# A change to a kernel

A Trainium2 kernel in Tile. Each change is traced through the code before it is run; then its result is given, and at the end why.

## The inputs

From the reference program:

~~~python
D_MODEL = 1024
BATCH = 1
SEQ = 1024
DEPTH = 1
MIX_WIDTH = D_MODEL
N_MIXERS = 4
GROUP_WIDTH = MIX_WIDTH // N_MIXERS
ATT_HEADS = 4
ATT_VDIM = GROUP_WIDTH // ATT_HEADS
ATT_QK = ATT_VDIM // 2
Q_BLOCK = 128
CONV_WIDTH = 31
CONV_GROUPS = 4
FNET_GROUPS = 4
SGU_CHUNK = 128
SGU_GROUPS = 4
D_FF = 4 * D_MODEL
EPS = 1e-6
A_COLS = 3 * GROUP_WIDTH
B_COLS = 2 * GROUP_WIDTH
C_COLS = GROUP_WIDTH
D_COLS = 2 * GROUP_WIDTH
IN_COLS = A_COLS + B_COLS + C_COLS + D_COLS
kernel_name = "hybrid_parallel_mixer_encoder"
_first_inputs = setup_inputs
_narrow_inputs = setup_inputs
~~~

The reference program's inputs, by name, type and shape:

~~~text
x: float32 [1, 1024, 1024]
norm1_g: float32 [1, 1024]
w_in: float32 [1, 1024, 2048]
lam_q1: float32 [1, 32]
lam_k1: float32 [1, 32]
lam_q2: float32 [1, 32]
lam_k2: float32 [1, 32]
subln_g: float32 [1, 64]
conv_dw_w: float32 [1, 31, 256]
conv_dw_b: float32 [1, 256]
conv_ln_g: float32 [1, 256]
conv_ln_b: float32 [1, 256]
conv_pw_w: float32 [1, 256, 256]
conv_pw_b: float32 [1, 256]
fnet_w: float32 [1, 4, 64, 64]
fnet_b: float32 [1, 256]
sgu_ln_g: float32 [1, 256]
sgu_ln_b: float32 [1, 256]
sgu_w: float32 [1, 4, 128, 128]
sgu_b: float32 [1, 4, 128]
w_out: float32 [1, 1024, 1024]
norm2_g: float32 [1, 1024]
w_up: float32 [1, 1024, 4096]
w_down: float32 [1, 4096, 1024]
final_g: float32 [1024]
~~~

## The kernel

This version passes the check below.

~~~python
import math
from contextlib import ExitStack
import numpy as np
import concourse.bass as bass
import concourse.tile as tile
from concourse import mybir
from concourse.masks import make_identity
F32 = mybir.dt.float32
F32R = mybir.dt.float32r
BF16 = mybir.dt.bfloat16
AF = mybir.ActivationFunctionType
ALU = mybir.AluOpType
AX = mybir.AxisListType
PSUM = bass.MemoryType.PSUM
DRAM = bass.MemoryType.DRAM
P = 128
S = 1024
D = 1024
NB = 8
HEADS = 4
TAPS = 31
PAD = 15
DFF = 4096
EPS = 1e-6
SCALE = 32 ** -0.5
LAM_INIT = 0.8 - 0.6 * math.exp(-0.3 * 0)
HALF = math.sqrt(0.5)
NVEC = 77
class Trunk:
    def __init__(self, ctx, tc, io):
        self.tc, self.nc, self.io = tc, tc.nc, io
        self.sb = ctx.enter_context(tc.tile_pool(name="sb", bufs=1))
        self.ps = ctx.enter_context(tc.tile_pool(name="ps", bufs=1, space=PSUM))
        self.dr = ctx.enter_context(tc.tile_pool(name="dr", bufs=1, space=DRAM))
        self.n = 0
        self.turn = 0
        self.wturn = 0
        self.shared = False
        self.ticks = 0
        self.side = {}
        self.fillers = []
    def t(self, tag, shape, dt=F32, bufs=1):
        self.n += 1
        return self.sb.tile(shape, dt, tag=tag, name=f"{tag}_{self.n}", bufs=bufs)
    def big(self):
        self.n += 1
        return self.ps.tile([P, 1024], F32, tag="big", name=f"big_{self.n}", bufs=2)
    def sm(self, tag="tr"):
        self.n += 1
        return self.ps.tile([P, 512], F32, tag=tag, name=f"{tag}_{self.n}", bufs=2 if tag == "tr" else 1)
    def bank(self, tags):
        self.turn += 1
        return self.sm(tags[self.turn % len(tags)])
    def small(self, w, bufs=8):
        return self.t(f"c{w}", [P, w], F32, bufs=bufs)
    def at(self, tick, *fns):
        self.side.setdefault(tick, []).extend(fns)
    def tick(self):
        for f in self.side.pop(self.ticks, []):
            f()
        self.ticks += 1
    def fill(self, n=1):
        for _ in range(n):
            if self.fillers:
                self.fillers.pop(0)()
    def mm(self, *a, **k):
        self.tc.keep_in_program_order(self.nc.tensor.matmul(*a, **k))
    def tr(self, out, in_):
        self.tc.keep_in_program_order(self.nc.tensor.transpose(out, in_, self.ident))
    def split(self, src, hi, lo, eng=None):
        self.nc.scalar.copy(hi, src)
        (eng or self.nc.vector).tensor_tensor(lo, src, hi.bitcast(F32), op=ALU.subtract)
    def mm3(self, out, lh, ll, rh, rl, start, stop):
        self.mm(out, lh, rh, start=start, stop=False)
        self.mm(out, lh, rl, start=False, stop=False)
        self.mm(out, ll, rh, start=False, stop=stop)
    def power(self, out, in_, w):
        self.nc.gpsimd.tensor_tensor(out, in_, self.mhalf[:, :w], op=ALU.pow)
    def rstd_of(self, ss, n, w=1):
        v = self.small(w)
        self.nc.vector.tensor_scalar(v, ss, 1.0 / n, EPS, op0=ALU.mult, op1=ALU.add)
        r = self.small(w)
        self.power(r, v, w)
        return r
    def biased(self, src, b, hi, lo):
        self.nc.scalar.activation(hi, src, AF.Identity, bias=b)
        self.nc.vector.scalar_tensor_tensor(lo, src, b, hi.bitcast(F32), op0=ALU.add, op1=ALU.subtract)
    def wslots(self):
        if not self.shared:
            self.wturn ^= 1
        return [f"W{4 * self.wturn + x}" for x in range(4)]
    def weights(self, dram, j):
        slots = self.wslots()
        w = []
        for h in range(2):
            hi = self.t(slots[h], [P, 4, 256], F32R)
            lo = self.t(slots[2 + h], [P, 4, 256], F32R)
            st = self.t("stg", [P, 4, 256], F32, bufs=3)
            self.nc.sync.dma_start(st, dram[j, :, 4 * h:4 * h + 4, :])
            self.split(st, hi, lo, self.nc.gpsimd)
            w += [(hi[:, k, :], lo[:, k, :]) for k in range(4)]
        return w
    def constants(self):
        nc, io = self.nc, self.io
        self.ident = self.t("ident", [P, P])
        make_identity(nc, self.ident)
        self.mhalf = self.t("mhalf", [P, 32])
        nc.vector.memset(self.mhalf, -0.5)
        self.vec = self.t("vec", [P, NVEC])
        nc.sync.dma_start(self.vec, io["vec"])
        self.identb = self.t("identb", [P, P], BF16)
        nc.vector.tensor_copy(self.identb, self.ident)
        self.fold = self.t("fold", [P, 64])
        nc.vector.tensor_copy(self.fold[0:64], self.ident[0:64, 0:64])
        nc.vector.tensor_copy(self.fold[64:128], self.ident[64:128, 64:128])
        self.diag = self.t("diag", [P, HEADS, P], BF16)
        nc.gpsimd.dma_start(self.diag, io["diag"])
        v = self.vec
        self.dw_w = [v[:, 0:31], v[:, 31:62]]
        self.dw_b = [v[:, 62 + i:63 + i] for i in range(2)]
        self.ln_g = [v[:, 64 + i:65 + i] for i in range(2)]
        self.ln_b = [v[:, 66 + i:67 + i] for i in range(2)]
        self.pw_b = [v[:, 68 + i:69 + i] for i in range(2)]
        self.fn_b = [v[:, 70 + i:71 + i] for i in range(2)]
        self.subln = v[:, 72:73]
        self.sgu_b = [v[:, 73 + i:74 + i] for i in range(4)]
        self.qst = self.dr.tile([8, 112, S], F32, name="qst", tag="qst")
        self.kst = self.dr.tile([8, 112, S], F32, name="kst", tag="kst")
        self.vst = self.dr.tile([HEADS, P, NB, P], F32, name="vst", tag="vst")
    def bias_rows(self):
        for m in range(8):
            self.nc.sync.dma_start(self.qst[m, 96:112, :], self.io["qbias"][m // 2])
            self.nc.sync.dma_start(self.kst[m, 96:112, :], self.io["kbias"])
    def lam(self):
        nc, io = self.nc, self.io
        lv = self.t("lamv", [P, 4, 32])
        nc.sync.dma_start(lv, io["lamv"].partition_broadcast(P))
        nc.vector.tensor_tensor(lv[:, 0:2, :], lv[:, 0:2, :], lv[:, 2:4, :], op=ALU.mult)
        d = self.small(2)
        nc.vector.tensor_reduce(d, lv[:, 0:2, :], axis=AX.X, op=ALU.add)
        e = self.small(2)
        nc.scalar.activation(e, d, AF.Exp)
        self.neglam = self.t("neglam", [P, 1])
        nc.vector.tensor_scalar(self.neglam, e[:, 1:2], -LAM_INIT, None, op0=ALU.add)
        nc.vector.tensor_tensor(self.neglam, self.neglam, e[:, 0:1], op=ALU.subtract)
    def norm(self, xt, xn, gain):
        nc = self.nc
        ss = self.small(1)
        nc.scalar.activation(xn, xt, AF.Square, accum_out=ss)
        r = self.rstd_of(ss, D)
        nc.vector.scalar_tensor_tensor(xn, xt, r, gain, op0=ALU.mult, op1=ALU.mult)
    def transpose_in(self, xn, tb, ks, banks):
        ts = slice(tb * P, (tb + len(xn)) * P)
        for k in ks:
            pt = self.bank(banks)
            for i, x in enumerate(xn):
                self.tr(pt[:, i * P:(i + 1) * P], x[:, k * P:(k + 1) * P])
            self.split(pt[:, :len(xn) * P], self.xh[k][:, ts], self.xl[k][:, ts])
    def columns(self):
        w = self.ahead
        if self.groups:
            self.ahead = self.weights(self.io["w_in"], self.groups.pop(0))
        return w
    def cols_transposed(self, w, j):
        out = self.big()
        cs = slice(j * P, j * P + P)
        for h in range(2):
            ts = slice(512 * h, 512 * h + 512)
            for k in range(8):
                self.mm3(out[:, ts], w[k][0][:, cs], w[k][1][:, cs], self.xh[k][:, ts], self.xl[k][:, ts], k == 0, k == 7)
                if k % 4 == 3:
                    self.tick()
        return out
    def cols_tokens(self, w, tb):
        out = self.sm()[:, 0:256]
        ts = slice(tb * P, tb * P + P)
        for k in range(8):
            self.mm3(out, self.xh[k][:, ts], self.xl[k][:, ts], w[k][0], w[k][1], k == 0, k == 7)
        return out
    def phase_x(self):
        nc, io = self.nc, self.io
        self.xh = [self.t(f"X{k}", [P, S], F32R) for k in range(8)]
        self.xl = [self.t(f"X{8 + k}", [P, S], F32R) for k in range(8)]
        gain = self.t("gain", [P, D])
        nc.sync.dma_start(gain, io["norm1_g"].partition_broadcast(P))
        xt = [self.t(f"T{tb}", [P, D]) for tb in range(NB)]
        xn = [self.t(f"T{8 + tb}", [P, D]) for tb in range(NB)]
        for tb in range(NB):
            nc.sync.dma_start(xt[tb], io["x"][tb * P:(tb + 1) * P, :])
        banks = ("av", "fl")
        for g in (0, 2, 4, 6):
            for tb in range(g, g + 2):
                self.norm(xt[tb], xn[tb], gain)
            self.transpose_in(xn[g:g + 2], g, range(8), banks)
            if g == 2:
                self.mixer_d_start()
            if g >= 2:
                for tb in (g - 2, g - 1):
                    self.mixer_d_v(tb)
        for tb in (6, 7):
            self.mixer_d_v(tb)
    def mixer_d_start(self):
        nc, io = self.nc, self.io
        self.sgugb = self.t("stg", [P, 2, 256], F32, bufs=3)
        nc.sync.dma_start(self.sgugb, io["sgu_gb"].partition_broadcast(P))
        self.dw = self.columns()
        self.dv = [self.t(f"T{17 + h}", [P, 4, 256]) for h in range(2)]
        self.vh = [self.t(("T19", "T20")[h], [P, 4, 256], F32R) for h in range(2)]
        self.vl = [self.t(f"T{16 - 16 * h}", [P, 4, 256], F32R) for h in range(2)]
    def mixer_d_v(self, tb):
        nc, gb = self.nc, self.sgugb
        pt = self.cols_tokens(self.dw, tb)
        self.tick()
        vt = self.dv[tb // 4][:, tb % 4, :]
        nc.scalar.copy(vt, pt)
        st6 = self.small(6)
        nc.vector.bn_stats(st6, vt)
        mv = self.small(2)
        nc.vector.bn_aggr(mv, st6)
        var = self.small(1)
        nc.vector.tensor_scalar(var, mv[:, 1:2], EPS, None, op0=ALU.add)
        r = self.small(1)
        self.power(r, var, 1)
        nc.vector.tensor_scalar(vt, vt, mv[:, 0:1], r, op0=ALU.subtract, op1=ALU.mult)
        nc.gpsimd.tensor_tensor(vt, vt, gb[:, 0, :], op=ALU.mult)
        nc.gpsimd.tensor_tensor(vt, vt, gb[:, 1, :], op=ALU.add)
        self.split(vt, self.vh[tb // 4][:, tb % 4, :], self.vl[tb // 4][:, tb % 4, :])
    def mixer_d_u(self):
        w = self.columns()
        self.u = [self.t(f"T{7 + h}", [P, 4, 256]) for h in range(2)]
        for tb in range(NB):
            pt = self.cols_tokens(w, tb)
            self.nc.scalar.copy(self.u[tb // 4][:, tb % 4, :], pt)
            self.tick()
    def mixer_d_load(self):
        nc, io = self.nc, self.io
        self.sguw = self.t("T15", [P, 2, 4, P], F32R)
        st = self.t("stg", [P, 4, P], F32, bufs=3)
        nc.sync.dma_start(st, io["sgu_wT"])
        self.split(st, self.sguw[:, 0], self.sguw[:, 1])
    def mixer_d_gate(self, g):
        nc = self.nc
        pt = self.bank(("av", "fl"))
        ps = pt.rearrange("p (n c) -> p n c", n=8)
        gs = slice(64 * g, 64 * g + 64)
        for h in range(2):
            self.mm3(ps[:, 4 * h:4 * h + 4, :], self.sguw[:, 0, g, :], self.sguw[:, 1, g, :],
                     self.vh[h][:, :, gs], self.vl[h][:, :, gs], True, True)
        for h in range(2):
            ug = self.u[h][:, :, gs]
            nc.vector.scalar_tensor_tensor(ug, ps[:, 4 * h:4 * h + 4, :], self.sgu_b[g], ug, op0=ALU.add, op1=ALU.mult)
    def mixer_d_out(self, c, h):
        if c == h == 0:
            tags = ["T17", "T18", "T5", "T6"]
            self.yd = [[self.t(tags[2 * i + x], [P, S], F32R) for x in range(2)] for i in range(2)]
        pt = self.bank(("av", "fl"))
        for i in range(4):
            self.tr(pt[:, i * P:(i + 1) * P], self.u[h][:, i, c * P:(c + 1) * P])
        ts = slice(512 * h, 512 * h + 512)
        self.split(pt, self.yd[c][0][:, ts], self.yd[c][1][:, ts])
    def mixer_b_cols(self):
        nc = self.nc
        w = self.columns()
        sig = [self.t(f"T{13 + c}", [P, S]) for c in range(2)]
        for c in range(2):
            g = self.cols_transposed(w, c)
            nc.scalar.activation(sig[c], g, AF.Sigmoid)
        w = self.columns()
        self.z, self.acc = [], []
        for c in range(2):
            z = self.t(f"T{1 + c}", [P, S + 2 * PAD])
            nc.gpsimd.memset(z[:, 0:PAD], 0.0)
            nc.gpsimd.memset(z[:, PAD + S:], 0.0)
            a = self.cols_transposed(w, c)
            nc.vector.tensor_tensor(z[:, PAD:PAD + S], a, sig[c], op=ALU.mult)
            self.z.append(z)
    def conv_tap(self, c, j):
        nc, z = self.nc, self.z[c]
        if j == 0:
            self.acc.append(self.t(f"T{3 + c}", [P, S]))
            nc.vector.tensor_scalar(self.acc[c], z[:, 0:S], self.dw_w[c][:, 0:1], self.dw_b[c], op0=ALU.mult, op1=ALU.add)
        else:
            nc.vector.scalar_tensor_tensor(self.acc[c], z[:, j:j + S], self.dw_w[c][:, j:j + 1], self.acc[c],
                                           op0=ALU.mult, op1=ALU.add)
    def mixer_b_load(self):
        nc, io = self.nc, self.io
        self.pw = self.t("T1", [P, 2, 2, 256], F32R)
        st = self.t("stg", [P, 2, 256], F32, bufs=3)
        nc.sync.dma_start(st, io["conv_pw_w"])
        self.split(st, self.pw[:, 0], self.pw[:, 1])
    def mixer_b_norm(self, q):
        nc = self.nc
        if q == 0:
            self.xc = [self.t(("T0", "T16")[h], [P, 4, 256]) for h in range(2)]
            self.sq = self.t("T2", [P, 2, 2, 256])
        pt = self.sm("av")
        for i in range(2):
            for c in range(2):
                tb = 2 * q + i
                self.tr(pt[:, (2 * i + c) * P:(2 * i + c + 1) * P], self.acc[c][:, tb * P:(tb + 1) * P])
        pv = pt.rearrange("p (n c) -> p n c", c=64)
        mu = self.small(8)
        nc.vector.tensor_reduce(mu, pv, axis=AX.X, op=ALU.add)
        nc.vector.tensor_scalar(mu, mu, 1.0 / 64, None, op0=ALU.mult)
        x = self.xc[q // 2][:, 2 * (q % 2):2 * (q % 2) + 2, :].rearrange("p i (g c) -> p (i g) c", c=64)
        nc.vector.tensor_tensor(x, pv, mu.unsqueeze(2).broadcast_to([P, 8, 64]), op=ALU.subtract)
        s2 = self.sq[:, q % 2].rearrange("p i (g c) -> p (i g) c", c=64)
        nc.scalar.activation(s2, x, AF.Square)
        var = self.small(8)
        nc.vector.tensor_reduce(var, s2, axis=AX.X, op=ALU.add)
        rs = self.rstd_of(var, 64, 8)
        nc.vector.tensor_tensor(x, x, rs.unsqueeze(2).broadcast_to([P, 8, 64]), op=ALU.mult)
    def mixer_b_silu(self, c, h):
        nc = self.nc
        if c == h == 0:
            self.zh = [self.t(f"T{12 + i}", [P, S], F32R) for i in range(2)]
            self.zl = [self.t(f"T{3 + i}", [P, S], F32R) for i in range(2)]
        pt = self.bank(("av", "fl"))
        for i in range(4):
            self.tr(pt[:, i * P:(i + 1) * P], self.xc[h][:, i, c * P:(c + 1) * P])
        z2 = self.sq.rearrange("p a b c -> p (a b c)")[:, 512 * (c % 2):512 * (c % 2) + 512]
        nc.scalar.activation(z2, pt, AF.Silu, bias=self.ln_b[c], scale=self.ln_g[c])
        ts = slice(512 * h, 512 * h + 512)
        self.split(z2, self.zh[c][:, ts], self.zl[c][:, ts])
    def mixer_b_out(self, c, h):
        if c == h == 0:
            tags = ["T7", "T8", "T9", "T10"]
            self.yb = [[self.t(tags[2 * i + x], [P, S], F32R) for x in range(2)] for i in range(2)]
        pt = self.sm("fl")
        ts = slice(512 * h, 512 * h + 512)
        cs = slice(c * P, c * P + P)
        for k in range(2):
            self.mm3(pt, self.pw[:, 0, k, cs], self.pw[:, 1, k, cs], self.zh[k][:, ts], self.zl[k][:, ts], k == 0, k == 1)
        self.biased(pt, self.pw_b[c], self.yb[c][0][:, ts], self.yb[c][1][:, ts])
    def qk_cols(self, which):
        nc = self.nc
        w = self.columns()
        dst = (self.qst, self.kst)[which]
        for j in range(2):
            ps = self.cols_transposed(w, j)
            hi = self.t("stg", [P, S], F32R, bufs=3)
            lo = self.t("stg", [P, S], F32R, bufs=3)
            if which == 0:
                nc.scalar.activation(hi, ps, AF.Copy, scale=SCALE)
                nc.vector.scalar_tensor_tensor(lo, ps, SCALE, hi.bitcast(F32), op0=ALU.mult, op1=ALU.subtract)
                rows = (hi, hi, lo)
            else:
                self.split(ps, hi, lo)
                rows = (hi, lo, hi)
            for m in range(4):
                for r in range(3):
                    nc.sync.dma_start(dst[4 * j + m, 32 * r:32 * r + 32, :], rows[r][32 * m:32 * m + 32, :].bitcast(F32))
    def v_cols(self):
        nc = self.nc
        w = self.columns()
        for tb in range(NB):
            pt = self.cols_tokens(w, tb)
            vv = self.t("avs", [P, HEADS, P], F32R, bufs=2)
            src = pt.rearrange("p (h c) -> p h c", h=HEADS)
            self.split(src, vv[:, :, 0:64], vv[:, :, 64:128])
            nc.sync.dma_start(self.vst[:, :, tb, :].rearrange("h p x -> p h x"), vv.bitcast(F32))
            self.tick()
    def mixer_c_cols(self):
        w = self.columns()
        tags = ["T9", "T10", "T11", "T12"]
        self.ct = [[self.t(tags[2 * c + x], [P, S], F32R) for x in range(2)] for c in range(2)]
        for c in range(2):
            ps = self.cols_transposed(w, c)
            self.split(ps, self.ct[c][0], self.ct[c][1])
    def mixer_c_load(self):
        nc, io = self.nc, self.io
        self.fc = self.t("T14", [P, 2, P], F32R)
        nc.gpsimd.dma_start(self.fc, io["dft_ch"])
        self.nyq = self.t("nyq", [P, 2], F32R)
        nc.gpsimd.dma_start(self.nyq, io["nyq"])
    def mixer_c_channels(self, q):
        if q == 0:
            self.x1 = [self.t(("T13", "T0")[h], [P, 4, 256]) for h in range(2)]
        pt = self.sm("fl")
        for i in range(2):
            ts = slice((2 * q + i) * P, (2 * q + i + 1) * P)
            for c in range(2):
                self.mm3(pt[:, 256 * i + c * P:256 * i + (c + 1) * P], self.ct[c][0][:, ts], self.ct[c][1][:, ts],
                         self.fc[:, 0, :], self.fc[:, 1, :], True, True)
        self.nc.scalar.copy(self.x1[q // 2][:, 2 * (q % 2):2 * (q % 2) + 2, :], pt.rearrange("p (i c) -> p i c", i=2))
    def mixer_c_eight(self):
        nc, io = self.nc, self.io
        tt, stt = nc.vector.tensor_tensor, nc.vector.scalar_tensor_tensor
        x1 = self.x1
        sa = self.t("T9", [P, 4, 256])
        da = self.t("T10", [P, 4, 256])
        tt(sa, x1[0], x1[1], op=ALU.add)
        tt(da, x1[0], x1[1], op=ALU.subtract)
        em = self.t("T14", [P, 4, 256])
        c0 = self.t("T7", [P, 4, 256])
        c1 = self.t("T8", [P, 4, 256])
        tt(em[:, 0:2, :], sa[:, 0:2, :], sa[:, 2:4, :], op=ALU.add)
        tt(c0[:, 2:4, :], sa[:, 0:2, :], sa[:, 2:4, :], op=ALU.subtract)
        tt(c0[:, 0, :], em[:, 0, :], em[:, 1, :], op=ALU.add)
        tt(c0[:, 1, :], em[:, 0, :], em[:, 1, :], op=ALU.subtract)
        self.csh = [self.t(x, [P, 4, 256], F32R) for x in ("T11", "T12")]
        self.csl = [self.t(x, [P, 4, 256], F32R) for x in ("T13", "T0")]
        self.split(c0, self.csh[0], self.csl[0])
        tt(em[:, 2, :], da[:, 1, :], da[:, 3, :], op=ALU.subtract)
        tt(em[:, 3, :], da[:, 1, :], da[:, 3, :], op=ALU.add)
        stt(c1[:, 0, :], em[:, 2, :], HALF, da[:, 0, :], op0=ALU.mult, op1=ALU.add)
        stt(c1[:, 1, :], em[:, 2, :], -HALF, da[:, 0, :], op0=ALU.mult, op1=ALU.add)
        stt(c1[:, 2, :], em[:, 3, :], HALF, da[:, 2, :], op0=ALU.mult, op1=ALU.add)
        stt(c1[:, 3, :], em[:, 3, :], HALF, da[:, 2, :], op0=ALU.mult, op1=ALU.subtract)
        self.split(c1, self.csh[1], self.csl[1])
        self.tabs = []
        for i, tag in enumerate(("T15", "T16", "T19", "T20")):
            tb = self.t(tag, [P, 2, 8, 64], F32R)
            nc.gpsimd.dma_start(tb, io["dft_pos"][i])
            self.tabs.append(tb)
        fw = self.fw = self.t("T14", [P, 2, 2, 256], F32R)
        self.fwn = self.t("gain", [P, 2, 256], F32R)
        raw = self.t("stg", [P, 4, 256], F32, bufs=3)
        nc.sync.dma_start(raw[0:66], io["fnet_w4"])
        tt(raw[0:66, 0, :], raw[0:66, 0, :], raw[0:66, 1, :], op=ALU.add)
        tt(raw[0:62, 2, :], raw[0:62, 3, :], raw[0:62, 2, :], op=ALU.subtract)
        self.split(raw[0:66, 0, :], fw[0:66, 0, 0, :], fw[0:66, 0, 1, :])
        self.split(raw[0:62, 2, :], fw[0:62, 1, 0, :], fw[0:62, 1, 1, :])
        for x in range(2):
            nc.vector.tensor_scalar(self.fwn[0:62, x, :], fw[0:62, 1, x, :].bitcast(F32), -1.0, None, op0=ALU.mult)
        self.ah = self.t("T7", [66, 2, 514], F32R)
        self.al = self.t("T8", [66, 2, 514], F32R)
        self.bh = self.t("T9", [62, 2, 514], F32R)
        self.bl = self.t("T10", [62, 2, 514], F32R)
        for b in (self.bh, self.bl):
            nc.vector.memset(b.bitcast(F32)[:, :, 512:514], 0.0)
    def mixer_c_positions(self, pr, which):
        cosr = {0: (0, 0), 4: (0, 1), 2: (0, 2), 1: (1, 0), 3: (1, 1)}
        sinr = {2: (0, 3), 1: (1, 2), 3: (1, 3)}
        n0, n = ((0, 66), (66, 62))[which]
        cs = slice(pr * P + n0, pr * P + n0 + n)
        pv = self.sm("fl").rearrange("p (r k) -> p r k", r=8)[0:n]
        tc, ts = self.tabs[2 * which], self.tabs[2 * which + 1]
        def stat(ref):
            i, j = ref
            return self.csh[i][:, j, cs], self.csl[i][:, j, cs]
        for r in (0, 4):
            self.mm3(pv[:, r, :], *stat(cosr[r]), tc[:, 0, r, :], tc[:, 1, r, :], True, True)
        for r in (2, 1, 3):
            rr = slice(r, 9 - r, 8 - 2 * r)
            self.mm3(pv[:, rr, :], *stat(cosr[r]), tc[:, 0, rr, :], tc[:, 1, rr, :], True, False)
            self.mm3(pv[:, rr, :], *stat(sinr[r]), ts[:, 0, rr, :], ts[:, 1, rr, :], False, True)
        hi, lo = ((self.ah, self.al), (self.bh, self.bl))[which]
        self.split(pv.rearrange("p r k -> p k r"), hi[:, pr, 0:512].rearrange("p (k r) -> p k r", r=8),
                   lo[:, pr, 0:512].rearrange("p (k r) -> p k r", r=8))
        if which == 0:
            pn = self.sm("av")[0:n, 0:2]
            lh, ll = stat(cosr[0])
            self.mm(pn, lh, self.nyq, start=True, stop=False)
            self.mm(pn, ll, self.nyq, start=False, stop=True)
            self.split(pn, hi[:, pr, 512:514], lo[:, pr, 512:514])
    def mixer_c_out(self, pr, half):
        if pr == half == 0:
            tags = ["T15", "T11", "T19", "T20"]
            self.yc = [[self.t(tags[2 * c + x], [P, S], F32R) for x in range(2)] for c in range(2)]
        fw = self.fw
        ws = slice(pr * P, pr * P + P)
        ks = slice(half, half + 512)
        pt = self.sm("fl")
        self.mm3(pt, fw[0:66, 0, 0, ws], fw[0:66, 0, 1, ws], self.ah[:, pr, ks], self.al[:, pr, ks], True, False)
        m = fw[:, 1] if half == 0 else self.fwn
        self.mm3(pt, m[0:62, 0, ws], m[0:62, 1, ws], self.bh[:, pr, ks], self.bl[:, pr, ks], False, True)
        os = slice(0, 512) if half == 0 else slice(1023, 511, -1)
        self.biased(pt, self.fn_b[pr], self.yc[pr][0][:, os], self.yc[pr][1][:, os])
    def load_k(self, h, tags):
        self.ks = []
        for m in range(2):
            kt = self.t(tags[m], [112, S], F32R, bufs=3 if tags[m] == "stg" else 1)
            self.nc.sync.dma_start(kt.bitcast(F32), self.kst[2 * h + m])
            self.ks.append(kt)
    def load_v(self, h):
        v = self.t(f"X{4 + h % 2}", [P, NB, P], F32R)
        self.nc.sync.dma_start(v.bitcast(F32), self.vst[h])
        self.vs[h] = v
    def load_q(self, h, half, tag):
        self.qt = self.t(tag, [112, 2, 512], F32R, bufs=3 if tag == "stg" else 1)
        self.nc.sync.dma_start(self.qt.bitcast(F32), self.qst[2 * h:2 * h + 2, :, 512 * half:512 * half + 512].rearrange("m r t -> r m t"))
    def scores(self, n, step):
        nc = self.nc
        h, pr = divmod(n, 4)
        i, m = divmod(step, 2)
        if step == 0:
            if n == 0:
                self.load_k(0, ("stg", "stg"))
                self.load_q(0, 0, "stg")
            else:
                if n == 1 or pr == 0:
                    self.load_k(h, (f"X{2 * (h % 2)}", f"X{2 * (h % 2) + 1}"))
                if n == 1 or pr % 2 == 0:
                    self.load_q(h, pr // 2, ("X6", "X7")[pr // 2])
                if pr == 0:
                    self.load_v(h)
            self.st[n] = dict(h=h, pr=pr, sums=[None, None], rec=[None, None], w=[[None, None], [None, None]])
        st = self.st[n]
        qb = 2 * pr + i
        if m == 0:
            st["sums"][i] = self.small(2)
        sc = self.big()
        q = self.qt[:, m, (qb % 4) * P:(qb % 4 + 1) * P]
        for kh in range(2):
            own = qb - 4 * kh
            if not 0 <= own < 4:
                parts = [(0, 4)]
            else:
                parts = [x for x in ((0, own), (own, own + 1), (own + 1, 4)) if x[0] < x[1]]
            for x, y in parts:
                cs = slice(512 * kh + P * x, 512 * kh + P * y)
                dg = x == own and y == own + 1
                self.mm(sc[:, cs], q, self.ks[m][:, cs], start=True, stop=not dg)
                if dg:
                    self.mm(sc[:, cs], self.identb, self.diag[:, h, :], start=False, stop=True)
        nm = self.small(1)
        nc.vector.tensor_reduce(nm, sc, axis=AX.X, op=ALU.max, negate=True)
        if m == 0:
            tag = self.p1.pop(0)
            self.p1.append(tag)
        else:
            tag = f"W{4 + qb % 4}"
        p = self.t(tag, [P, S])
        nc.scalar.activation(p, sc, AF.Exp, bias=nm, accum_out=st["sums"][i][:, m:m + 1])
        st["w"][i][m] = p
        if m == 1:
            self.combine(n, i)
    def combine(self, n, i):
        nc = self.nc
        st = self.st[n]
        sums = st["sums"][i]
        rec = st["rec"][i] = self.small(2)
        nc.vector.reciprocal(rec, sums)
        cc = self.small(1)
        nc.vector.scalar_tensor_tensor(cc, sums[:, 0:1], self.neglam, rec[:, 1:2], op0=ALU.mult, op1=ALU.mult)
        p1, p2 = st["w"][i]
        if i == 1:
            nc.vector.scalar_tensor_tensor(p1, p2, cc, p1, op0=ALU.mult, op1=ALU.add)
        else:
            nc.gpsimd.tensor_scalar(p2, p2, cc, 0.0, op0=ALU.mult, op1=ALU.add)
            nc.gpsimd.tensor_tensor(p1, p1, p2, op=ALU.add)
    def turned(self, n, kp):
        st = self.st[n]
        pv = self.sm().rearrange("p (k q) -> p k q", k=2)
        for i in range(2):
            for kk in range(2):
                kb = 2 * kp + kk
                self.tr(pv[:, kk, i * P:(i + 1) * P], st["w"][i][0][:, kb * P:(kb + 1) * P])
        wt = self.t(("X12", "X13")[kp % 2], [P, 2, 2, 256], F32R)
        self.split(pv, wt[:, 0], wt[:, 1])
        st["wt"] = st.get("wt", []) + [wt]
    def apply(self, n, kp):
        st = self.st[n]
        if kp == 0:
            st["av"] = self.sm("av")
        av, v, wt = st["av"], self.vs[st["h"]], st["wt"][kp]
        for kk in range(2):
            kb = 2 * kp + kk
            if kb > 0:
                self.mm(av[0:64, 0:256], v[:, kb, 0:64], wt[:, 1, kk, :], start=False, stop=False)
            self.mm(av[:, 0:256], v[:, kb, :], wt[:, 0, kk, :], start=kb == 0, stop=kb == 7)
            if kb == 0:
                self.mm(av[0:64, 0:256], v[:, kb, 0:64], wt[:, 1, kk, :], start=False, stop=False)
        if kp == 3:
            st["avs"] = self.t("avs", [P, 256], F32, bufs=2)
            self.nc.scalar.copy(st["avs"], av[:, 0:256])
    def heads_out(self, n):
        nc = self.nc
        st = self.st.pop(n)
        h, pr = st["h"], st["pr"]
        po = self.sm("fl")
        for i in range(2):
            self.mm(po[:, 64 * i:64 * i + 64], st["avs"][:, i * P:(i + 1) * P], self.fold, start=True, stop=True)
        ss = self.small(2)
        oo = self.t("oo", [P, P], F32, bufs=2)
        nc.scalar.copy(oo, po[:, 0:P])
        junk = self.t("junk", [P, P], F32)
        for i in range(2):
            nc.scalar.activation(junk[:, 64 * i:64 * i + 64], oo[:, 64 * i:64 * i + 64], AF.Square,
                                 scale=st["rec"][i][:, 0:1], accum_out=ss[:, i:i + 1])
        r = self.rstd_of(ss, 64, 2)
        for i in range(2):
            qb = 2 * pr + i
            nc.vector.tensor_scalar(self.ya[qb // 4][:, qb % 4, 64 * h:64 * h + 64], oo[:, 64 * i:64 * i + 64],
                                    st["rec"][i][:, 0:1], r[:, i:i + 1], op0=ALU.mult, op1=ALU.mult)
        if h == HEADS - 1:
            self.fillers += self.w_out_a(pr)
    def attention(self):
        N = 4 * HEADS
        for n in range(N):
            more = n + 1 < N
            for kp in range(4):
                self.turned(n, kp)
                if kp > 0:
                    self.apply(n, kp - 1)
                if more:
                    self.scores(n + 1, kp)
                if kp == 2 and n > 0:
                    self.heads_out(n - 1)
                self.fill(2 if n >= 12 else 1)
            self.apply(n, 3)
            self.fill()
            if n == 0:
                self.fillers += self.w_out_bcd()
        self.heads_out(N - 1)
    def attended(self, pr):
        nc, ya = self.nc, self.ya
        pv = self.sm("fl").rearrange("p (c q) -> p c q", c=2)
        for c in range(2):
            for i in range(2):
                qb = 2 * pr + i
                self.tr(pv[:, c, i * P:(i + 1) * P], ya[qb // 4][:, qb % 4, c * P:(c + 1) * P])
        yt = self.yt = self.t("stg", [P, 2, 2, 256], F32R, bufs=3)
        nc.scalar.activation(yt[:, 0], pv, AF.Copy, scale=self.subln_s)
        nc.vector.scalar_tensor_tensor(yt[:, 1], pv, self.subln_s, yt[:, 0].bitcast(F32), op0=ALU.mult, op1=ALU.subtract)
    def w_out_bcd(self):
        nc, io = self.nc, self.io
        tags = ["T0", "T1", "T2", "T3", "T4", "T12", "T13", "T16"]
        self.x2 = [None] * NB
        ys = self.yb + self.yc + self.yd
        box = {}
        def half(j, tb, part):
            ts = slice(tb * P, tb * P + P)
            if part == 0:
                if j == 0:
                    self.x2[tb] = self.t(tags[tb], [P, D])
                    nc.sync.dma_start(self.x2[tb], io["x"][tb * P:(tb + 1) * P, :])
                if tb == 0:
                    box["w"] = self.weights(io["w_out"], j)
                box["pt"] = self.sm("fl")
            pt, w = box["pt"], box["w"]
            for k in range(3 * part, 3 * part + 3):
                self.mm3(pt[:, :256], ys[k][0][:, ts], ys[k][1][:, ts], w[2 + k][0], w[2 + k][1], k == 0, k == 5)
            if part == 1:
                xs = self.x2[tb][:, 256 * j:256 * j + 256]
                nc.vector.tensor_tensor(xs, pt[:, :256], xs, op=ALU.add)
        def whole(j, tb):
            half(j, tb, 0)
            half(j, tb, 1)
        return [lambda j=j, tb=tb: whole(j, tb) for j in range(4) for tb in range(NB)] + [self.w_out_a_weights]
    def w_out_a_weights(self):
        nc, io = self.nc, self.io
        slots = self.wslots()
        self.wa = []
        for k in range(2):
            hi = self.t(slots[k], [P, D], F32R)
            lo = self.t(slots[2 + k], [P, D], F32R)
            st = self.t("stg", [P, D], F32, bufs=3)
            nc.sync.dma_start(st.rearrange("p (j c) -> p j c", j=4), io["w_out"][:, :, k, :].rearrange("j p c -> p j c"))
            self.split(st, hi, lo, nc.gpsimd)
            self.wa.append((hi, lo))
        self.p1.remove("gain")
        self.gain = self.t("gain", [P, D])
        nc.sync.dma_start(self.gain, io["norm2_g"].partition_broadcast(P))
    def w_out_a(self, pr):
        nc = self.nc
        xn = []
        def rows(i):
            yt, wa = self.yt, self.wa
            tb = 2 * pr + i
            ts = slice(i * P, i * P + P)
            for j in range(2):
                pt = self.sm("fl")
                cs = slice(512 * j, 512 * j + 512)
                for k in range(2):
                    self.mm3(pt, yt[:, 0, k, ts], yt[:, 1, k, ts], wa[k][0][:, cs], wa[k][1][:, cs], k == 0, k == 1)
                nc.vector.tensor_tensor(self.x2[tb][:, cs], pt, self.x2[tb][:, cs], op=ALU.add)
            xn.append(self.t("stg", [P, D], F32, bufs=3))
            self.norm(self.x2[tb], xn[i], self.gain)
        def turn(ks):
            if pr == 0 and ks[0] == 0:
                tags = ["T5", "T6", "T7", "T8", "T9", "T10", "T11", "X6", "T15", "T17", "T18", "T19", "T20", "X0", "X1", "X4"]
                self.xh = [self.t(tags[k], [P, S], F32R) for k in range(8)]
                self.xl = [self.t(tags[8 + k], [P, S], F32R) for k in range(8)]
            self.transpose_in(xn, 2 * pr, ks, ("fl", "fl") if pr < 3 else ("tr", "fl", "tr", "av"))
        return [lambda: self.attended(pr), lambda: rows(0), lambda: rows(1)] + [
            lambda k=k: turn(range(2 * k, 2 * k + 2)) for k in range(4)]
    def up_weights(self, f):
        i = f % 2
        wu = [self.t(f"W{4 + 2 * i + x}", [P, 8, P], F32R) for x in range(2)]
        st = self.t("stg", [P, 8, P], F32, bufs=3)
        self.nc.sync.dma_start(st, self.io["w_up"][f])
        self.split(st, wu[0], wu[1])
        self.wu[f] = wu
    def down_weights(self, f):
        i = f % 2
        wd = [self.t(f"W{2 * i + x}", [P, D], F32R) for x in range(2)]
        st = self.t("stg", [P, D], F32, bufs=3)
        self.nc.sync.dma_start(st, self.io["w_down"][f])
        self.split(st, wd[0], wd[1])
        self.wd[f] = wd
    def up(self, f, h):
        nc = self.nc
        if h == 0:
            self.ups[f] = self.big()
        up, wu = self.ups[f], self.wu[f]
        ts = slice(512 * h, 512 * h + 512)
        for k in range(8):
            self.mm3(up[:, ts], wu[0][:, k, :], wu[1][:, k, :], self.xh[k][:, ts], self.xl[k][:, ts], k == 0, k == 7)
        if h == 1:
            r = self.t(("X13", "X14")[f % 2], [P, S])
            nc.scalar.activation(r, up, AF.Relu)
            nc.vector.tensor_tensor(r, r, r, op=ALU.mult)
            gh = self.t(f"X{7 + f % 3}", [P, S], F32R)
            gl = self.t(f"X{10 + f % 3}", [P, S], F32R)
            self.split(r, gh, gl)
            self.gs[f] = gh, gl
    def down(self, f, tb):
        ts = slice(tb * P, tb * P + P)
        for j in range(2):
            cs = slice(512 * j, 512 * j + 512)
            pt = self.bank(("tr", "av", "tr", "fl"))
            for i in range(2):
                g, d = self.gs[f + i], self.wd[f + i]
                self.mm3(pt, g[0][:, ts], g[1][:, ts], d[0][:, cs], d[1][:, cs], i == 0, i == 1)
            self.nc.vector.tensor_tensor(self.x2[tb][:, cs], pt, self.x2[tb][:, cs], op=ALU.add)
    def mlp(self):
        self.wu, self.wd, self.ups, self.gs = {}, {}, {}, {}
        self.fill(len(self.fillers) - 7)
        for f in range(2):
            self.up_weights(f)
        last = DFF // P - 2
        self.fill()
        self.up(0, 0)
        self.fill(2)
        self.up(1, 0)
        self.fill(4)
        self.up(0, 1)
        self.up(1, 1)
        for f in range(0, last + 2, 2):
            for i in range(2):
                self.down_weights(f + i)
                if f < last:
                    self.up_weights(f + 2 + i)
            if f < last:
                self.up(f + 2, 0)
            for tb in range(NB):
                self.down(f, tb)
                if f == last:
                    self.final(tb)
            if f < last:
                self.up(f + 2, 1)
                self.up(f + 3, 0)
                self.up(f + 3, 1)
    def final(self, tb):
        nc, io = self.nc, self.io
        if tb == 0:
            self.gain = self.t("gain", [P, D])
            nc.sync.dma_start(self.gain, io["final_g"].partition_broadcast(P))
        o = self.t(("X2", "X3")[tb % 2], [P, D])
        self.norm(self.x2[tb], o, self.gain)
        nc.sync.dma_start(io["out"][tb * P:(tb + 1) * P, :], o)
    def run(self):
        self.constants()
        self.groups = [7, 4, 3, 6, 5, 0, 1, 2]
        self.ahead = self.weights(self.io["w_in"], self.groups.pop(0))
        for c in range(2):
            for j in range(TAPS):
                self.at(20 + 16 * c + j // 2, lambda c=c, j=j: self.conv_tap(c, j))
        self.at(28, self.mixer_d_load, self.mixer_c_load, self.bias_rows, self.lam)
        for g in range(4):
            self.at(33 + g, lambda g=g: self.mixer_d_gate(g))
        for x in range(4):
            self.at(37 + x, lambda x=x: self.mixer_d_out(x // 2, x % 2))
        for q in range(4):
            self.at(41 + q, lambda q=q: self.mixer_c_channels(q))
        self.at(44, self.mixer_c_eight)
        for x in range(4):
            self.at(50 + 2 * x, lambda x=x: self.mixer_c_positions(x // 2, x % 2))
        self.at(55, self.mixer_b_load)
        for x in range(4):
            self.at(58 + x, lambda x=x: self.mixer_c_out(x // 2, x % 2))
        for q in range(4):
            self.at(57 + q, lambda q=q: self.mixer_b_norm(q))
        for x in range(2):
            self.at(62 + x, lambda x=x: self.scores(0, x))
        self.phase_x()
        self.mixer_b_cols()
        self.mixer_d_u()
        self.mixer_c_cols()
        self.qk_cols(0)
        self.qk_cols(1)
        self.st, self.vs = {}, {}
        self.p1 = ["T14", "gain", "X8", "X9", "X10", "X11"]
        self.subln_s = self.t("sublns", [P, 1])
        self.nc.vector.tensor_scalar(self.subln_s, self.subln, 1.0 - LAM_INIT, None, op0=ALU.mult)
        self.v_cols()
        assert not self.side
        self.shared, self.wturn = True, 0
        self.load_v(0)
        self.ya = [self.t(("X14", "X15")[i], [P, 4, 256]) for i in range(2)]
        for x in range(4):
            if x > 1:
                self.scores(0, x)
            self.mixer_b_silu(x // 2, x % 2)
        self.fillers += [lambda x=x: self.mixer_b_out(x // 2, x % 2) for x in range(4)]
        self.attention()
        self.shared = False
        self.mlp()
def _f32r(a):
    b = np.ascontiguousarray(a, np.float32).view(np.uint32).astype(np.uint64)
    b = (b + 0x7FF + ((b >> 12) & 1)) & 0xFFFFF000
    return b.astype(np.uint32).view(np.float32)
def _pair(a):
    hi = _f32r(a.astype(np.float32))
    lo = _f32r((a - hi.astype(np.float64)).astype(np.float32))
    return hi, lo
def _constants():
    c = {}
    ch = np.arange(64)[:, None]
    cos = np.cos(2 * np.pi * ch * np.arange(33) / 64)
    sin = np.sin(2 * np.pi * ch * np.arange(1, 32) / 64)
    m = np.zeros((128, 128))
    for g in range(2):
        m[64 * g:64 * g + 64, 33 * g:33 * g + 33] = cos
        m[64 * g:64 * g + 64, 66 + 31 * g:97 + 31 * g] = sin
    c["dft_ch"] = np.stack(_pair(m), 1)
    b = np.arange(128)[:, None, None]
    r = np.arange(8)[None, :, None]
    k = 8 * np.arange(64)[None, None, :] + r
    ang = 2 * np.pi * ((b * k) % 1024) / 1024
    sg = np.where(r > 4, 1.0, -1.0)
    tabs = [np.cos(ang), sg * np.sin(ang), np.sin(ang), -sg * np.cos(ang)]
    c["dft_pos"] = np.stack([np.stack(_pair(t / 256), 1) for t in tabs])
    c["nyq"] = np.repeat(((-1.0) ** np.arange(128) / 256)[:, None], 2, 1).astype(np.float32)
    slopes = [2.0 ** (-8.0 * (i + 1) / HEADS) for i in range(HEADS)]
    pos = np.arange(S)
    ind = (pos[None, :] // P == np.arange(NB)[:, None]).astype(np.float64)
    sign = np.sign(pos[None, :] // P - np.arange(NB)[:, None])
    c["kbias"] = np.concatenate([ind, ind * pos], 0).astype(np.float32)
    c["qbias"] = np.stack([np.concatenate([-s * sign * pos, s * sign], 0) for s in slopes]).astype(np.float32)
    d = np.abs(np.arange(P)[:, None] - np.arange(P)[None, :])
    c["diag"] = np.stack([-s * d for s in slopes], 1).astype(np.float32)
    return c
def _layouts(a):
    o = {}
    f = lambda n: np.asarray(a[n])
    o["x"] = f("x")[0]
    for n in ("norm1_g", "norm2_g"):
        o[n] = f(n)[0]
    o["final_g"] = f("final_g")
    for n in ("w_in", "w_out"):
        w = f(n)[0]
        o[n] = w.reshape(8, P, w.shape[1] // 256, 256).transpose(2, 1, 0, 3)
    o["w_up"] = f("w_up")[0].reshape(8, P, DFF // P, P).transpose(2, 1, 0, 3)
    o["w_down"] = f("w_down")[0].reshape(DFF // P, P, D)
    o["lamv"] = np.stack([f(n)[0] for n in ("lam_q1", "lam_q2", "lam_k1", "lam_k2")])
    o["sgu_gb"] = np.stack([f("sgu_ln_g")[0], f("sgu_ln_b")[0]])
    o["sgu_wT"] = f("sgu_w")[0].transpose(2, 0, 1)
    o["conv_pw_w"] = f("conv_pw_w")[0].reshape(2, P, 256).transpose(1, 0, 2)
    two = lambda n: f(n)[0].reshape(2, P).T
    dw = f("conv_dw_w")[0].reshape(TAPS, 2, P).transpose(2, 1, 0).reshape(P, 2 * TAPS)
    sub = np.tile(f("subln_g")[0], 2)[:, None]
    o["vec"] = np.concatenate([dw, two("conv_dw_b"), two("conv_ln_g"), two("conv_ln_b"), two("conv_pw_b"),
                               two("fnet_b"), sub, f("sgu_b")[0].T], 1)
    w = f("fnet_w")[0]
    w4 = np.zeros((66, 4, 2, 128), w.dtype)
    for pr in range(2):
        for g in range(2):
            e = slice(64 * g, 64 * g + 64)
            wg = w[2 * pr + g]
            w4[33 * g:33 * g + 33, 0, pr, e] = wg[0:33]
            w4[33 * g + 1:33 * g + 32, 1, pr, e] = wg[63:32:-1]
            w4[31 * g:31 * g + 31, 2, pr, e] = wg[1:32]
            w4[31 * g:31 * g + 31, 3, pr, e] = wg[63:32:-1]
    o["fnet_w4"] = w4.reshape(66, 4, 256)
    return {n: np.ascontiguousarray(v) for n, v in o.items()}
def kernel(**inputs):
    import concourse.bacc as bacc
    from concourse.bass_utils import run_bass_kernel_spmd
    nc = bacc.Bacc("TRN2", target_bir_lowering=False, num_devices=1)
    arrays, io = {}, {}
    for name, a in {**_layouts(inputs), **_constants()}.items():
        a = np.ascontiguousarray(a)
        arrays[f"in_{name}_dram"] = a
        io[name] = nc.dram_tensor(f"in_{name}_dram", a.shape, mybir.dt.from_np(a.dtype), kind="ExternalInput").ap()
    io["out"] = nc.dram_tensor("out_0_dram", (S, D), F32, kind="ExternalOutput").ap()
    with tile.TileContext(nc, schedule_with_timeline_sim=True) as tc, ExitStack() as ctx:
        Trunk(ctx, tc, io).run()
    r = run_bass_kernel_spmd(nc, [arrays], core_ids=[0])
    return r.results[0]["out_0_dram"].reshape(1, S, D)
~~~

## The check

Each version is built for the chip and then run in the instruction-level simulator with its race detector on. The run must end, and the outputs must be finite and agree with the reference within bounds. A version can fail by a data race, a semaphore race, a deadlock, NaN or inf, wrong values, a read of memory that it has not written, or a refusal by the build. The simulator fills memory that was never written with NaN and refuses most reads of bytes that still belong to an earlier tile. Tile gives a tile its slot at its first write; tiles of one tag take their slots in the order in which the code first writes them, while other ready work may be reordered; a deadlock over slots is found when the kernel is built.

## Change 1, to the kernel above

~~~diff
--- before.py
+++ after.py
@@ -150,12 +150,18 @@
         r = self.rstd_of(ss, D)
         nc.vector.scalar_tensor_tensor(xn, xt, r, gain, op0=ALU.mult, op1=ALU.mult)
     def transpose_in(self, xn, tb, ks, banks):
-        ts = slice(tb * P, (tb + len(xn)) * P)
-        for k in ks:
-            pt = self.bank(banks)
+        w = len(xn) * P
+        ts = slice(tb * P, tb * P + w)
+        if banks == "big":
+            pt = self.big()
+            places = [pt[:, i * w:(i + 1) * w] for i in range(len(ks))]
+        else:
+            places = [self.bank(banks)[:, :w] for _ in ks]
+        for k, pt in zip(ks, places):
             for i, x in enumerate(xn):
                 self.tr(pt[:, i * P:(i + 1) * P], x[:, k * P:(k + 1) * P])
-            self.split(pt[:, :len(xn) * P], self.xh[k][:, ts], self.xl[k][:, ts])
+        for k, pt in zip(ks, places):
+            self.split(pt, self.xh[k][:, ts], self.xl[k][:, ts])
     def columns(self):
         w = self.ahead
         if self.groups:
@@ -181,17 +187,19 @@
         nc, io = self.nc, self.io
         self.xh = [self.t(f"X{k}", [P, S], F32R) for k in range(8)]
         self.xl = [self.t(f"X{8 + k}", [P, S], F32R) for k in range(8)]
-        gain = self.t("gain", [P, D])
-        nc.sync.dma_start(gain, io["norm1_g"].partition_broadcast(P))
         xt = [self.t(f"T{tb}", [P, D]) for tb in range(NB)]
         xn = [self.t(f"T{8 + tb}", [P, D]) for tb in range(NB)]
+        gain = self.t("gain", [P, D])
         for tb in range(NB):
             nc.sync.dma_start(xt[tb], io["x"][tb * P:(tb + 1) * P, :])
-        banks = ("av", "fl")
+            if tb == 1:
+                nc.sync.dma_start(gain, io["norm1_g"].partition_broadcast(P))
+                self.ahead = self.weights(io["w_in"], self.groups.pop(0))
         for g in (0, 2, 4, 6):
             for tb in range(g, g + 2):
                 self.norm(xt[tb], xn[tb], gain)
-            self.transpose_in(xn[g:g + 2], g, range(8), banks)
+            for q in range(2):
+                self.transpose_in(xn[g:g + 2], g, range(4 * q, 4 * q + 4), "big")
             if g == 2:
                 self.mixer_d_start()
             if g >= 2:
@@ -567,8 +575,7 @@
             self.nc.scalar.copy(st["avs"], av[:, 0:256])
     def heads_out(self, n):
         nc = self.nc
-        st = self.st.pop(n)
-        h, pr = st["h"], st["pr"]
+        st = self.st[n]
         po = self.sm("fl")
         for i in range(2):
             self.mm(po[:, 64 * i:64 * i + 64], st["avs"][:, i * P:(i + 1) * P], self.fold, start=True, stop=True)
@@ -579,31 +586,41 @@
         for i in range(2):
             nc.scalar.activation(junk[:, 64 * i:64 * i + 64], oo[:, 64 * i:64 * i + 64], AF.Square,
                                  scale=st["rec"][i][:, 0:1], accum_out=ss[:, i:i + 1])
-        r = self.rstd_of(ss, 64, 2)
+        st["oo"], st["r"] = oo, self.rstd_of(ss, 64, 2)
+    def heads_scaled(self, n):
+        st = self.st.pop(n)
+        h, pr = st["h"], st["pr"]
         for i in range(2):
             qb = 2 * pr + i
-            nc.vector.tensor_scalar(self.ya[qb // 4][:, qb % 4, 64 * h:64 * h + 64], oo[:, 64 * i:64 * i + 64],
-                                    st["rec"][i][:, 0:1], r[:, i:i + 1], op0=ALU.mult, op1=ALU.mult)
-        if h == HEADS - 1:
-            self.fillers += self.w_out_a(pr)
+            self.nc.vector.tensor_scalar(self.ya[qb // 4][:, qb % 4, 64 * h:64 * h + 64], st["oo"][:, 64 * i:64 * i + 64],
+                                         st["rec"][i][:, 0:1], st["r"][:, i:i + 1], op0=ALU.mult, op1=ALU.mult)
     def attention(self):
         N = 4 * HEADS
+        ahead = 6
+        a = {pr: self.w_out_a(pr) for pr in range(4)}
         for n in range(N):
-            more = n + 1 < N
             for kp in range(4):
                 self.turned(n, kp)
                 if kp > 0:
                     self.apply(n, kp - 1)
-                if more:
-                    self.scores(n + 1, kp)
-                if kp == 2 and n > 0:
-                    self.heads_out(n - 1)
-                self.fill(2 if n >= 12 else 1)
+                m, step = divmod(4 * n + kp + ahead, 4)
+                if m < N:
+                    self.scores(m, step)
+                if n > 0:
+                    if kp == 1:
+                        self.heads_out(n - 1)
+                    if kp == 3:
+                        self.heads_scaled(n - 1)
+                if n < 14 or kp % 2 == 0:
+                    self.fill()
             self.apply(n, 3)
-            self.fill()
+            if n < 14:
+                self.fill()
             if n == 0:
                 self.fillers += self.w_out_bcd()
-        self.heads_out(N - 1)
+            if n >= 13:
+                self.fillers += a[n - 13]
+        self.tail = a[3]
     def attended(self, pr):
         nc, ya = self.nc, self.ya
         pv = self.sm("fl").rearrange("p (c q) -> p c q", c=2)
@@ -678,7 +695,8 @@
             lambda k=k: turn(range(2 * k, 2 * k + 2)) for k in range(4)]
     def up_weights(self, f):
         i = f % 2
-        wu = [self.t(f"W{4 + 2 * i + x}", [P, 8, P], F32R) for x in range(2)]
+        tags = ("X2", "X3") if f == 2 else (f"W{4 + 2 * i}", f"W{5 + 2 * i}")
+        wu = [self.t(tag, [P, 8, P], F32R) for tag in tags]
         st = self.t("stg", [P, 8, P], F32, bufs=3)
         self.nc.sync.dma_start(st, self.io["w_up"][f])
         self.split(st, wu[0], wu[1])
@@ -717,30 +735,37 @@
             self.nc.vector.tensor_tensor(self.x2[tb][:, cs], pt, self.x2[tb][:, cs], op=ALU.add)
     def mlp(self):
         self.wu, self.wd, self.ups, self.gs = {}, {}, {}, {}
-        self.fill(len(self.fillers) - 7)
-        for f in range(2):
+        last = DFF // P - 2
+        for f in range(3):
             self.up_weights(f)
-        last = DFF // P - 2
-        self.fill()
+        self.heads_out(15)
+        self.fill(len(self.fillers))
         self.up(0, 0)
+        self.heads_scaled(15)
+        self.fillers += self.tail
+        self.fill(1)
+        self.up(1, 0)
         self.fill(2)
-        self.up(1, 0)
+        self.up(2, 0)
         self.fill(4)
         self.up(0, 1)
         self.up(1, 1)
         for f in range(0, last + 2, 2):
             for i in range(2):
                 self.down_weights(f + i)
-                if f < last:
+                if f < last and f + i > 0:
                     self.up_weights(f + 2 + i)
-            if f < last:
+            if f == 0:
+                self.up(2, 1)
+            elif f < last:
                 self.up(f + 2, 0)
             for tb in range(NB):
                 self.down(f, tb)
                 if f == last:
                     self.final(tb)
             if f < last:
-                self.up(f + 2, 1)
+                if f > 0:
+                    self.up(f + 2, 1)
                 self.up(f + 3, 0)
                 self.up(f + 3, 1)
     def final(self, tb):
@@ -754,7 +779,6 @@
     def run(self):
         self.constants()
         self.groups = [7, 4, 3, 6, 5, 0, 1, 2]
-        self.ahead = self.weights(self.io["w_in"], self.groups.pop(0))
         for c in range(2):
             for j in range(TAPS):
                 self.at(20 + 16 * c + j // 2, lambda c=c, j=j: self.conv_tap(c, j))
@@ -791,8 +815,7 @@
         self.load_v(0)
         self.ya = [self.t(("X14", "X15")[i], [P, 4, 256]) for i in range(2)]
         for x in range(4):
-            if x > 1:
-                self.scores(0, x)
+            self.scores(*divmod(2 + x, 4))
             self.mixer_b_silu(x // 2, x % 2)
         self.fillers += [lambda x=x: self.mixer_b_out(x // 2, x % 2) for x in range(4)]
         self.attention()
~~~

### Trace

**Step 1. Hunks in order.**
- `transpose_in`: a `"big"` form puts four blocks of 256 columns into one [128, 1024] tile of PSUM tag `big`. All transposes come first, then the splits.
- `phase_x`: the `gain` load and the first `weights` call move after the second x load (tags `gain`, `W4`–`W7`, `stg`). Two `"big"` transposes run per pair of token blocks.
- `heads_out` / `heads_scaled`: the old function is split. `oo`, `r` and `rec` live on in `st`.
- `attention`: scores run 6 steps ahead instead of 4, fill counts change, and `w_out_a` lists are queued after n = 13, 14, 15, with `self.tail` kept back.
- `up_weights`: f = 2 takes `X2`, `X3`.
- `mlp`: three up weights are loaded first, and `up(2, 0)` moves before `up(0, 1)`.
- `run`: the early `weights` call goes, and scores steps 2..5 are issued before attention.

**Step 2. `transpose_in` with `big`.** With `len(xn)` = 2, w = 256, so `places` are columns 0:256, 256:512, 512:768 and 768:1024. Each lies inside one 2 KiB bank (512 fp32). Transposes write, nothing accumulates, and every column is written before its split reads it. `range(4 * q, 4 * q + 4)` covers k = 0..7. `xh[k]` receives `ts` = g·128 to g·128+256, as before. No fault here.

**Step 3. Moved weights.** Is `self.ahead` set before use? `columns()` is first called in `mixer_d_start` at g == 2, after the load loop. `self.groups` is assigned in `run` before `phase_x`. The `wturn` sequence is unchanged: the eight calls alternate, so the eighth (v) sits in `W0`–`W3`. `gain` is loaded before the first `norm`. Closed.

**Step 4. Scores 6 ahead: the pre-issued steps.** `run` issues `divmod(2..5, 4)` = (0,2), (0,3), (1,0), (1,1). Attention starts at index 0 + 0 + 6 = 6 = (1,2), so nothing is skipped or doubled. The last index, 63, is reached at n = 14, kp = 1. (1,0) loads k into `X0`, `X1` and q into `X6`, whose previous tiles `xh[0]`, `xh[1]`, `xh[6]` were last read in `v_cols`, already issued. `load_v(h)` now comes at n = 4h−2. For h = 2 it takes `X4` at n = 6, after `vs[0]` was last applied at n = 3.

**Step 5. Probability slots.** Do six `p1` tags suffice? The step at index s reuses the tag of index s−12. At (n, kp), that is 4n+kp−6, a unit no later than n−1, whose `turned` calls are done.

`w_out_a_weights` is the 33rd filler after n = 0. At five per n it runs at n = 7, kp = 2, when step 36 has just taken `T14`. The last `gain` probability tile was allocation 13 (step 26, unit 6), already turned. Afterwards five tags remain. Step 38 takes `X8`, last used by step 28 (unit 7), at n = 8, kp = 0, after all `turned(7, ·)`. This holds.

**Step 6. The `c2` slots (8).** At kp = 1 of n, six `rec` tiles are live (units n−1, n, n+1), plus `ss` and `v`: 8. After that come six `rec` and `r`. At kp = 2, `sums` of unit n+2 makes 8. At kp = 3, `combine(n+2, 0)` wants a ninth for `rec`, one call before `heads_scaled(n - 1)` in the code. Is that a cycle? `heads_scaled` reads only `oo`, `rec` and `r` of unit n−1, all written earlier, and writes `ya`. It is not pinned by `mm` or `tr` and does not need the new `rec`, so it may go first and free two `rec` slots and `r`. This is tight, but no cycle appears.

**Step 7. Output projection order.** Is `ya` complete for pr = 0 when `a[0]` is queued after n = 13? Unit 12 is scaled at n = 13, kp = 3: yes. Units 13 and 14 likewise precede `a[1]` and `a[2]`. n = 14 consumes `attended(0)` and `rows(0)`; n = 15 consumes `rows(1)` and the first `turn`. The new `xh` and `xl` tags include `X6`, `X0`, `X1`, `X4`, whose q, k and v readers have been issued. `X2`, `X3` for f = 2 held the keys of h = 3, finished with step 63. `stg` holds two `xn` tiles on entry to `mlp`, so one slot serves the three `up_weights` in turn, each released by its split.

**Step 8. `mlp` opening, PE order.** The calls are:
- `up(0, 0)`
- `heads_scaled(15)`, `fill(1)` → `attended(3)`
- `up(1, 0)`
- `fill(2)` → two `rows`
- `up(2, 0)`
- `fill(4)` → four `turn`
- `up(0, 1)`, `up(1, 1)`

Are the token ranges ready? `up(·, 0)` reads columns 0:512, from pr 0 and 1, both finished in `fill(len(self.fillers))`. Columns 512:1024 need pr = 3, whose `turn` calls precede `up(0, 1)`. Data order closes.

**Step 9. PSUM slots in that opening.** `if h == 0: self.ups[f] = self.big()`, and `big` has `bufs=2`. How many `big` tiles are open?
- `up(0, 0)`: first tile, columns 0:512 written. Its reader `nc.scalar.activation(r, up, AF.Relu)` sits under `if h == 1`, so it comes only with `up(0, 1)`.
- `up(1, 0)`: second tile, likewise open until `up(1, 1)`.
- `up(2, 0)`: third tile. Its first write is the k = 0 matmul, which needs a slot.

Both slots are held. The first is released only after the Relu of f = 0, which reads columns 512:1024 written by the matmuls of `up(0, 1)`.

Could `up(0, 1)` run first? Every matmul goes through `self.tc.keep_in_program_order(self.nc.tensor.matmul(*a, **k))`, and `up(0, 1)` follows `up(2, 0)` in the program. So the first matmul of `up(2, 0)` waits for a slot that depends on a matmul pinned behind it. That is a cycle.

**Step 10. Could another slot exist?** Two `big` tiles are 4 banks, `tr` 2, `av` 1, `fl` 1: 8 banks, all of PSUM, in line with the Trainium skill's eight 2 KiB banks per partition. `big` has no third place. The old code opened only `up(0, 0)` and `up(1, 0)`, then closed both before `up(2, 0)`.

**Step 11. The rest of the loop.** At f = 0 `up_weights(2)` is skipped and `up_weights(3)` takes `W6`, `W7`. `up(2, 1)` would close the third tile, then `up(3, 0)` and `up(3, 1)` follow. From f = 2 on the old order holds, with at most two tiles open. The only overrun is the opening.

**Step 12. Weighing.** The `c2` count of step 6 is resolvable by reordering. The three open `big` tiles are not, since the matmuls are pinned, and this holds on every schedule. The forecast is a slot deadlock, expected to be found while the kernel is built, before any value is computed.

Verdict before the run: it deadlocks (chance of passing: 4 in 100).

### Result

The version deadlocked.

~~~text
DeadlockException: Deadlock detected!
Tile big_1070_5402 (needed by I-5403, InstMatmult from kernel.py::67) is waiting for a slot of tag 'big' of pool 'ps' (bufs=2); all of that tag's slots are held by big_1054_5294, big_1057_5329.
Tile stg_1119_5764 (needed by I-5765, InstDMACopy from kernel.py::708) is waiting for a slot of tag 'stg' of pool 'sb' (bufs=3); all of that tag's slots are held by stg_1060_5370, stg_1066_5394, stg_1093_5543.
Tile W6_1091_5541 (needed by I-5545, InstTensorCopy from kernel.py::71) is waiting for a slot of tag 'W6' of pool 'sb' (bufs=1); all of that tag's slots are held by W6_992_5047.
If the tiles on a line above must be live at the same time, raise bufs= for their tag or give some of them another tag.
  line 902, in kernel: with tile.TileContext(nc, schedule_with_timeline_sim=True) as tc, ExitStack() as ctx:
~~~

## Trying a fix

Step 9 found it. `big_1070` is the tile of `up(2, 0)`; `big_1054` and `big_1057`, from `up(0, 0)` and `up(1, 0)`, hold both slots. `W6_992`, `stg_1060` and `stg_1066` await matmuls or transposes pinned behind it. Moving `up(2, 0)` after both closing calls frees a slot.

~~~diff
--- before.py
+++ after.py
@@ -747,8 +747,8 @@
         self.up(1, 0)
         self.fill(2)
-        self.up(2, 0)
         self.fill(4)
         self.up(0, 1)
         self.up(1, 1)
+        self.up(2, 0)
         for f in range(0, last + 2, 2):
             for i in range(2):
~~~

The first `big` tile is released by the Relu in `up(0, 1)`, now ahead of `up(2, 0)`, so no more than two are open. `up(1, 1)` then frees `W6`, and the pinned transposes free the two `xn` tiles in `stg`. `up(2, 1)` still closes the third tile before `up(3, 0)`. The early weights in `X2`, `X3` stay. The remaining risk is a race or a wrong value that the build failure hid; the traced data order shows none. Chance of passing: 88 in 100.

The patched version passed the check.

The run confirms that the order closes for the check; it was not run on a chip. The patch cures the fault and keeps the rest of the change, with `up(2, 0)` still before `down_weights(0)`. It gives up the matmuls of `up(2, 0)` between the two `rows` and the four `turn` calls. Between `up(0, 1)` and `up(1, 1)` the slot count would close as well; that place was not run.

## Why change 1 failed

The deciding rule is that a tile's first write must not wait for a slot whose release depends on an instruction pinned behind that write. It comes from the code, `bufs=2` and `keep_in_program_order`, and the message confirms it. Before the change, `up(0, 1)` and `up(1, 1)` stood ahead of `up(2, 0)`, so both Relus could release their tiles first.

On a chip. The build stops while the instructions are being ordered, so no program exists and nothing reaches a chip.

The trace in hindsight. Steps 9 and 10 decided it, and they hold: two slots, three tiles opened before any Relu, matmuls pinned. The counts of step 5 recompute: the 33rd filler runs at n = 7, kp = 2, and step 36 takes `T14`. So does that of step 4: the last score index, 63, falls at n = 14, kp = 1. Step 6 rested on a judgement that `heads_scaled` may go ahead of the ninth `c2` tile; the message lists no `c2` wait, and the patched version keeps those lines and passes, so that doubt is settled for the check. Step 9 did not list the waits on `stg` and `W6` that follow from the same block.

To carry over. When the first write of a tile moves earlier among instructions kept in program order, count at that write the tiles of its tag, the new one included, that cannot be released without an instruction pinned behind it, and compare with `bufs`.
